# A change to a kernel

A Trainium2 kernel in raw Bass. Each change is traced through the code before it is run; then its result is given, and at the end why.

## The inputs

From the reference program:

~~~python
D_MODEL = 1024
BATCH = 1
SEQ = 128
DEPTH = 2
DEC_BATCH = 1
DEC_SEQ = 256
PAST_LEN = 128
GRID_W = 64
BRANCH_W = 512
N_BRANCH = 4
H_A = 4
DH_A = 128
MLSTM_CHUNK = 128
H_B = 8
DH_B = 64
NA_ROWS = 8
NA_COLS = 16
NA_QCB = 16
NA_KSPAN = 32
H_C = 8
KV_C = 2
DH_C = 64
SWA_WINDOW = 128
SWA_BLK = 128
H_D = 4
DH_D = 64
QBLK = 128
N_GROUPS = 4
EXP_PER_GROUP = 4
N_EXPERTS = N_GROUPS * EXP_PER_GROUP
TOP_K_INNER = 2
D_EXPERT = 256
ROPE_BASE = 10000.0
EPS = 1e-6
IN_SPLITS = (H_A * DH_A, H_A * DH_A, H_A * DH_A, H_A * DH_A, 2 * H_A, 2 * H_A,
             H_B * DH_B, H_B * DH_B, H_B * DH_B,
             H_C * DH_C, KV_C * DH_C, KV_C * DH_C,
             H_D * 2 * DH_D, H_D * 2 * DH_D, H_D * 2 * DH_D,
             N_BRANCH * D_MODEL)
N_IN = sum(IN_SPLITS)
kernel_name = 'hybrid_diffusion_trunk_step'
F32 = jnp.float32
~~~

The reference program's inputs, by name, type and shape:

~~~text
x_prompt: float32 [1, 128, 1024]
x_sample: float32 [1, 256, 1024]
cache_nat_k: float32 [1, 2, 128, 8, 64]
cache_nat_v: float32 [1, 2, 128, 8, 64]
cache_swa_k: float32 [1, 2, 128, 2, 64]
cache_swa_v: float32 [1, 2, 128, 2, 64]
cache_diff_k: float32 [1, 2, 128, 4, 128]
cache_diff_v: float32 [1, 2, 128, 4, 128]
state_mlstm_C: float32 [1, 2, 2, 4, 128, 128]
state_mlstm_n: float32 [1, 2, 2, 4, 128]
state_mlstm_m: float32 [1, 2, 2, 4]
c: float32 [1, 1024]
c_ctx: float32 [1024]
norm_mix: float32 [2, 1024]
norm_ffn: float32 [2, 1024]
norm_final: float32 [1024]
w_mod: float32 [2, 1024, 6144]
b_mod: float32 [2, 6144]
w_in: float32 [2, 1024, 10000]
mlstm_i_bias: float32 [2, 2, 4]
mlstm_f_bias: float32 [2, 2, 4]
mlstm_norm: float32 [2, 512]
nat_rpb: float32 [2, 8, 15, 31]
swa_sink: float32 [2, 8]
diff_lq1: float32 [2, 64]
diff_lk1: float32 [2, 64]
diff_lq2: float32 [2, 64]
diff_lk2: float32 [2, 64]
diff_subln: float32 [2, 128]
w_branch: float32 [2, 4, 512, 1024]
w_out: float32 [2, 1024, 1024]
router_group: float32 [2, 1024, 4]
router_expert: float32 [2, 1024, 16]
w_exp_gate: float32 [2, 16, 1024, 256]
w_exp_up: float32 [2, 16, 1024, 256]
w_exp_down: float32 [2, 16, 256, 1024]
~~~

## The kernel

This version passes the check below. Parts that the changes do not touch are left out, as marked.

~~~python
from contextlib import ExitStack
import numpy as np
import concourse.bass as bass
from concourse import mybir
F32 = mybir.dt.float32
F32R = mybir.dt.float32r
ALU = mybir.AluOpType
ACT = mybir.ActivationFunctionType
AX = mybir.AxisListType.X
P = 128
D = 1024
DEPTH = 2
# ... lines 13 to 15 left out
H_A, DH_A = 4, 128
H_B, DH_B = 8, 64
KV_C = 2
H_D = 4
NEXP, DEXP = 16, 256
KD = D // P
ROOT_D = 32.0
assert ROOT_D ** 2 == D
EPS = 1e-6
NEG = -1e30
CHUNKS = [("proj", s, 512, 4) for s in ("Aq", "Ak", "Av", "Ao", "Cq")]
CHUNKS += [("proj", "Ckv", 256, 2)]
CHUNKS += [("proj", s, 512, 4) for s in ("Bq", "Bk", "Bv", "Dq", "Dk", "Dv")]
for _n in range(4):
    for _h in range(2):
        CHUNKS += [("gate", (_n, _h), 512, 4), ("branch", (_n, _h), 512, 2)]
CHUNKS += [("wout", _h, 512, 4) for _h in range(2)]
CHUNK_NO = {c[1] if c[0] == "proj" else c[:2]: i for i, c in enumerate(CHUNKS)}
GEMM = []
for _c, (_kind, _arg, _w, _nu) in enumerate(CHUNKS):
    GEMM += [(_c, _i, _nu) for _i in range(_nu)]
NG = len(GEMM)
FIRST_UNIT = {}
for _g, (_c, _i, _nu) in enumerate(GEMM):
    if _i == 0:
        FIRST_UNIT[_c] = _g
LAST_UNIT = {c: FIRST_UNIT[c] + CHUNKS[c][3] - 1 for c in FIRST_UNIT}
GRP = 4
NT = GRP + (TILES * P - GRP) // P
OVER = NT - GRP
UNITS = [(_e, _u) for _e in (0, 1) for _u in range(4)] + [(0, 4), (0, 5)]
UNITS += [(_e, _u) for _e in (2, 3) for _u in range(4)]
UNITS += [(_e, _u) for _e in (1, 2, 3) for _u in (4, 5)]
GATED = [UNITS.index((_e, 3)) for _e in range(GRP)]
TURN_HID = (5, 11, 15, 19)
TURN_NEXT = 18
LEAD = 6
assert LEAD <= min(GATED + list(TURN_HID)) + 3
LAST_SEL = 8
ROW = D + GRP
UT = len(UNITS)
NMOD = 6 * KD
MQ = 4
TYPES = "ABCD"
TP = [(ty, w, j) for ty in "ABCD" for w in "qk" for j in range(2 if (ty, w) == ("C", "k") else 4)]
MU = [(0, 0), (1, 1), (0, 2), (1, 2), (0, 1), (1, 0)]
MUPD = [0, 1, 2, 3]
AU = [(ty, t, j) for ty in "BCD" for t in range(TILES) for j in (range(4) if t < 2 else (0, 2))]
NA = len(AU) // 3
ROPE = [("C", "q", 0), ("C", "q", 1), ("C", "k", 0), ("C", "k", 2), ("C", "k", 1),
        ("D", "q", 0), ("D", "q", 1), ("D", "k", 0), ("D", "k", 1)]
ROPE_AFTER = (20, 21, 22, 22, 23, 43, 45, 47, 49)
BIASED = [u for u, (ty, t, j) in enumerate(AU) if ty in "BC" and t < 2]
SMALL = 36
BUSY_RANK, BUSY_PLACE = (0, 14), (0, 28)
NLOG = 20
SELECT_GATES = 4
TABLES = (12, 15)
BUSY_FIRST = (10, 32)
BUSY_BEGIN, BUSY_END, BUSY_GEMM = 6, 20, 10
FOUR = ("T0", "T1", "S0", "S1")
NEXT = 2 * MQ
LATE = NEXT + MQ
OFFRING = [*range(NEXT), *range(LATE, LATE + MQ)]
assert DEPTH == 2
def schedule():
    after = {g: [] for g in range(-1, NG)}
    inner = {}
    def put(g, *steps):
        after[g] += steps
    def put_inside(g, t, *steps):
        inner.setdefault((g, t), []).extend(steps)
    put(0, *(("mod", j) for j in range(NEXT, NEXT + MQ)))
    put(1, ("quad3",))
    put(0, ("dma", "stateC"))
    put(4, ("mgate",))
    put_inside(5, 1, ("mturn",))
    put(5, ("tp", "A", "q", 0), ("tp", "A", "q", 1))
    put(6, ("tp", "A", "q", 2), ("tp", "A", "q", 3), ("mcum",))
    put(9, ("tp", "A", "k", 0), ("tp", "A", "k", 1))
    put(10, ("tp", "A", "k", 2), ("tp", "A", "k", 3))
    for m in range(len(MU)):
        put(11 + 4 * m, ("m1", m))
        put(13 + 4 * m, ("m2", m))
        put(14 + 4 * m, ("m3", m))
    put(LAST_UNIT[CHUNK_NO["Bv"]] + 2, ("dma", "outB"))
    put(LAST_UNIT[CHUNK_NO["Ckv"]] + 2, ("dma", "outC"))
    put(35, ("dma", "loadB"), ("hn", 0))
    put(37, ("hr", 0))
    for i in range(4):
        put(36 + i, ("tp", "B", "q", i), ("tp", "B", "k", i))
    put(LAST_UNIT[CHUNK_NO["Dv"]] + 2, ("dma", "outD"))
    def attention(g, first):
        for i in range(NA + 3):
            at = []
            if 1 <= i < NA + 1:
                at.append(("sn", first + i - 1))
            if i >= 3:
                at.append(("pv", first + i - 3))
            if 2 <= i < NA + 2:
                at.append(("pt", first + i - 2))
            if i < NA:
                at.append(("sc", first + i))
            if first < 2 * NA or i < NA + 1:
                put(g + i, *at)
            elif i == NA + 1:
                put_inside(g + NA + 1, 1, *at)
            else:
                put(g + NA + 1, *at)
        return g + NA + 2
    g = attention(40, 0)
    for i in range(4):
        put(40 + i // 2, ("to", 0, i))
    for at, r in zip(ROPE_AFTER, ROPE):
        put(at, ("rope",) + r)
    for i in range(4):
        put_inside(g - 3 + i // 2, 2, ("tp", "C", "q", i))
# ... lines 133 to 143 left out
    for j in range(16, NMOD):
        q = 36 + j // MQ * MQ + MQ - 1
# ... lines 146 to 180 left out
def mod_block(j):
    if j >= 2 * KD:
        return j
    q, g, i = j // MQ, j // 2 % 2, j % 2
# ... lines 185 to 212 left out
class Signal:
    def __init__(self, handle, name, per_layer, unit=1, credit=0):
        self.handle, self.name, self.per_layer, self.unit, self.credit, self.n = handle, name, per_layer, unit, credit, 0
    def of(self, instruction):
        instruction.then_inc(self.handle, self.unit)
        self.n += 1
    def at(self, layer, index):
        return self.handle, self.value(layer, index)
    def in_tile(self, layer, tile, per_tile, index):
        return self.handle, (layer * NT + tile) * per_tile + (index + 1 + self.credit)
    def value(self, layer, index):
        return layer * (self.per_layer * self.unit) + (index + 1 + self.credit) * self.unit
def program(nc, a, out, counts):
    layers = DEPTH if counts else 1
    ctx = ExitStack()
    with ctx:
# ... lines 229 to 260 left out
        h_sorted = nc.dram_tensor("h_sorted", (NT * P, ROW), F32, kind="Internal").ap()
        g_scratch = nc.dram_tensor("rows_scratch", (4, 16, P), F32, kind="Internal").ap()
        y_sorted = nc.dram_tensor("y_sorted", (NT * P, D), F32, kind="Internal").ap()
# ... lines 264 to 279 left out
        modn = sb("modn", [P, 2, NEXT // 2, 2])
# ... lines 281 to 304 left out
        order = sb("order", [P, 4 + NT + P])
# ... lines 306 to 335 left out
        assert len(home) == NEXT
        lead = nc.alloc_sbuf_tensor_at("lead", [P, 2, D], F32, offset=bhi0_at)
        first_home = home[0:5] + [lead[:, c, :] for c in range(2)] + [gbc[:, 1, :]]
        assert len(first_home) == NEXT
        late_home = more[0:TILES] + [gbc[:, 0, :]]
        assert len(late_home) == MQ
# ... lines 342 to 366 left out
        nx_in = [sg(f"nx_in{q}", 16, credit=MQ) for q in range(NEXT // MQ)]
        nx_pe, nx_act, nxt_pe, nx_dve = (sg("nx_pe", credit=NEXT), sg("nx_act", credit=1), sg("nxt_pe", credit=1),
# ... lines 369 to 464 left out
        def route(dve, need, own, tt, whole_row, rows_low, next_mods, unit_low):
# ... lines 466 to 497 left out
            for t in range(TILES):
                ins = V.tensor_scalar(sel[:, t, :], order[:, 4 + NT:4 + NT + P], cum[:, t, 0:1], gsel[:, t, 0:1],
# ... lines 500 to 531 left out
            rt_dve.of(tt(rw[:, :, 12:13], m2, m1, ALU.subtract))
            unit_low(CONV + 1)
            need(rt_act, 0)
            own(V.tensor_reduce(rw[:, :, 14:15], rw[:, :, 0:4], AX, ALU.add))
            own(V.tensor_scalar(rw[:, :, 15:16], rw[:, :, 4:5], 1.0, None, ALU.add))
            own(tt(rw[:, :, 14:15], rw[:, :, 14:15], rw[:, :, 15:16], ALU.mult))
            own(V.reciprocal(rw[:, :, 15:16], rw[:, :, 14:15]))
            own(tt(sel2, sel2, b4(rw[:, :, 4:5]), ALU.mult))
            own(tt(sel1, sel1, sel2, ALU.add))
            gates_dve.of(tt(hn[:, :, D:ROW], sel1, b4(rw[:, :, 15:16]), ALU.mult))
            unit_low(CONV + 2)
            need(sg_pe, 0)
            q_gate.of(V.tensor_copy(gate[:, :], O[:, 0:GRP]))
            next_mods()
            def tables():
                own(V.tensor_scalar(rw[:, :, 13:14], slot, float(-(NT - 1) * P), None, ALU.add))
                own(V.tensor_scalar(first, order[:, 4:4 + OVER], base[:, 1:2], None, ALU.is_ge))
                for g in (2, 3):
                    own(V.scalar_tensor_tensor(first, order[:, 4:4 + OVER], base[:, g:g + 1], first, ALU.is_ge, ALU.add))
                own(V.tensor_scalar(first, first, float(UT), None, ALU.mult))
                for k in range(UT // RAW):
                    gidx_dve.of(V.tensor_scalar(gidx[:, :].rearrange("p (t k) -> p t k", t=OVER)[:, :, k:k + 1],
                                                first.unsqueeze(2), float(RAW * k), None, ALU.add))
            def last_places():
                for t in range(TILES):
                    ins = V.tensor_scalar(sel[:, t, :], order[:, 4 + NT:4 + NT + P], rw[:, t, 13:14], None, ALU.is_equal)
                sel_dve.of(ins)
            return tables, last_places
        block = ctx.enter_context(nc.Block())
        @block.sync
        def _(sp):
            def next_mod(where, j, layer):
                return sp.dma_start(where, a["units"][layer * NU + RINGN + j])
            for dst, src in ((cond[:, :, :], a["cond"]), (ident[:, :], a["ident"])):
                sp.dma_start(dst, src).then_inc(cond_in, 16)
            for q in range(NEXT // MQ):
                for j in range(MQ * q, MQ * q + MQ):
                    next_mod(first_home[j], j, 0).then_inc(nx_in[q].handle, 16)
                if q == 0:
                    for t in range(TILES):
                        sp.dma_start(x[:, t, :], a["tokens"][t]).then_inc(tokens_in, 16)
            for l in range(layers):
                def need(s, i):
                    sp.wait_ge(s.handle, s.value(l, i))
                gs = [None if s[0] == "mod" else s[1] for s in STREAM]
                def released(p):
                    if p < 0:
                        sp.wait_ge(*e_lo.in_tile(l, 0, UT, p))
                    elif gs[p] is None:
                        sp.wait_ge(*mod_pe.at(l, ORDER[p][1] - NEXT))
                    else:
                        sp.wait_ge(*lo_done.at(l, gs[p]))
                def load(p):
                    w_in[p % RAW].of(sp.dma_start(raw[:, p % RAW, :], a["units"][bass.ds(l * NU + p, 1), :, :]
                                                  .rearrange("a p n -> p (a n)")))
                def layer_of(name, n=1):
                    return a[name][bass.ds(l, 1)]
                pc_in.of(sp.dma_start(pcol[:, :], layer_of("pcol").rearrange("a p n -> p (a n)")))
                for p in range(RAW):
                    released(p - RAW)
                    load(p)
                sp.wait_ge(*layer_end.at(l, -1))
                for i in range(MQ):
                    lq_in.of(sp.dma_start(late_home[i], a["units"][bass.ds(l * NU + (RINGN + NEXT + i), 1), :, :]
                                          .rearrange("a p n -> p (a n)")))
                par_in.of(sp.dma_start(prow[:, :], layer_of("prow").rearrange("a n -> (a n)").partition_broadcast(P)))
                par_in.of(sp.dma_start(small[:, :, :], layer_of("small").rearrange("a p k n -> p (a k) n")))
                p = 0
                for s in SCHEDULE:
                    if s[0] in ("mod", "gemm") and p < RINGN:
                        if p + RAW < RINGN:
                            released(p)
                            load(p + RAW)
                        p += 1
                    elif s == ("dma", "saveX"):
                        sp.wait_ge(tokens_in, 16 * TILES)
                        sp.wait_ge(*layer_end.at(l, -1))
                        x_saved.of(sp.dma_start(a["x_scratch"].rearrange("t p n -> p t n"), x))
                    elif s == ("dma", "stateC"):
                        ct_in.of(sp.dma_start(cT[:, :, 0:DH_A], layer_of("state_C").rearrange("a p h n -> p (a h) n")))
                    elif s == ("experts",):
                        def expert_load(n, block):
                            r = n % RING
                            w = w_more[r] if r < RAW else w_in[r - RAW]
                            w.of(sp.dma_start(
                                expert_raw(n), a["units"][bass.ds(block + (l * NU + len(STREAM) + n % RAW), 1), :, :]
                                .rearrange("a p n -> p (a n)")))
                        def block_at(b):
                            return sp.value_load(gidx[0:1, b:b + 1], min_val=0, max_val=GRP * UT - RAW)
                        def next_layer(j):
                            nx_in[j // MQ].of(next_mod(home[j], j, DEPTH - 1))
                        need(sc_pe, len(AU) - 1)
                        more_layers = l < DEPTH - 1
                        for j in range(3 if more_layers else 0):
                            next_layer(j)
                        need(*unit_done(LAST_UNIT[CHUNK_NO["branch", (3, 1)]]))
                        for j in range(3, 5 if more_layers else 3):
                            next_layer(j)
                        need(mt_pe, 3)
                        need(kv_out["D"], 1)
                        for n in range(TILES):
                            expert_load(n, 0)
                        def last_of(r):
                            return max(p for p in range(RINGN) if p % RAW == r)
                        for j in range(5, NEXT if more_layers else 5):
                            released(last_of(j - 3))
                            next_layer(j)
                        for r in (0, 1, 5) if more_layers else range(RAW):
                            released(last_of(r))
                            expert_load(RAW + r, RAW)
                        need(*evacuated(CHUNK_NO["wout", 1], TILES - 1))
                        sp.wait_ge(*g_out.at(l, 3))
                        load_gate(sp, 3)
                        need(router_dve, WHOLE + TILES - 1)
                        for n in range(TILES, RAW):
                            expert_load(n, 0)
                        if more_layers:
                            need(nx_pe, NEXT - 1)
                            for r in (2, 3, 4):
                                expert_load(RAW + r, RAW)
                        def next_block(i, k, block):
                            for n in range(k * RAW, (k + 1) * RAW):
                                sp.wait_ge(*e_lo.in_tile(l, i, UT, n))
                                expert_load(n, block)
                        with sp.Fori(0, GRP - 1) as i:
# ... lines 657 to 661 left out
                        for i in range(GRP, NT):
# ... lines 663 to 670 left out
            sp.dma_start(qTf[:, 0:D], a["norm_final"].partition_broadcast(P)).then_inc(fin_gain_in, 16)
            for t in range(TILES):
                sp.wait_ge(fin_y_dve, t + 1)
                sp.dma_start(out["tokens"][t], xn[:, t, :]).then_inc(fin_out, 16)
            sp.wait_ge(fin_out, 16 * TILES)
            for s, n in ((kv_out["B"], 2), (kv_out["C"], 2), (kv_out["D"], 2), (m_out, 6), (x_saved, 1), (g_out, 4)):
                sp.wait_ge(s.handle, 16 * n * DEPTH)
        @block.gpsimd
        def _(pool):
# ... lines 680 to 684 left out
            pool.memset(dummy[:, 0:1], 0.0).then_inc(lo_done.handle, RAW)
            pool.memset(dummy[:, 9:10], 0.0).then_inc(e_unit.handle, RAW)
            pool.memset(dummy[:, 10:11], 0.0).then_inc(e_lo.handle, RAW)
            pool.memset(dummy[:, 11:12], 0.0).then_inc(yo_free.handle, 1)
            for l in range(layers):
                chain = [0]
                def need(s, i):
                    pool.wait_ge(s.handle, s.value(l, i))
# ... lines 693 to 711 left out
                for s in SCHEDULE:
# ... lines 713 to 737 left out
                    elif s == ("mgate",):
                        own(pool.memset(zeros, 0.0))
                        carry()
                        for i in range(NT):
                            zero_out.of(pool.dma_start(h_sorted[i * P:(i + 1) * P, :], zeros))
                        zero_out.of(pool.dma_start(y_sorted[(NT - 1) * P:NT * P, :], zeros[:, 0:D]))
# ... lines 744 to 764 left out
                    elif s == ("route",):
                        need(zero_out, NT)
# ... lines 767 to 772 left out
                    elif s == ("experts",):
# ... lines 774 to 776 left out
                        def rows_out(i):
# ... lines 778 to 780 left out
                            pool.wait_ge(y_out.handle, y_out.value(l, 0) + i * 16)
# ... lines 782 to 786 left out
                        if l < DEPTH - 1:
                            pool.wait_ge(*nx_pe.at(l, NEXT - 1))
                        rows_in(1)
                        with pool.Fori(0, NT - 2) as i:
# ... lines 791 to 795 left out
                        pool.wait_ge(*e_hid.in_tile(l, NT - 2, GRP, GRP - 1))
                        gates(NT - 1)
                        rows_out(NT - 2)
                        hs_in.n += NT - 3
                        y_out.n += NT - 3
                        pool.wait_ge(*e_lo.in_tile(l, NT - 1, UT, RING + TILES - 1))
# ... lines 802 to 814 left out
        def _(act):
            act.wait_ge(cond_in, 32)
            nc.scalar.activation(cond_t, cond[:, :, :], ACT.Tanh, scale=0.5).then_inc(cond_act, 1)
            nc.scalar.activation(dummy[:, 1:2], ident[:, 0:1], ACT.Copy).then_inc(hi_done.handle, RAW)
# ... lines 819 to 823 left out
            for l in range(layers):
                chain = [0]
                def need(s, i):
                    act.wait_ge(s.handle, s.value(l, i))
# ... lines 828 to 831 left out
                def split(g):
                    p = POS_OF[g]
                    w = w_in[p % RAW]
                    act.wait_ge(w.handle, w.value(l, p // RAW))
# ... lines 836 to 838 left out
                def high(i, n):
                    r = n % RING
                    w, first = (w_more[r], 0) if r < RAW else (w_in[r - RAW], len(range(r - RAW, RINGN, RAW)))
                    act.wait_ge(w.handle, w.value(l, first + n // RING) + i * (16 * (UT // RING)))
# ... lines 843 to 860 left out
                for s in SCHEDULE:
                    if s[0] == "norm":
# ... lines 863 to 884 left out
                        def late_rows(q):
                            act.wait_ge(*mod_pe.at(l, MQ * q + MQ - 1))
# ... lines 887 to 991 left out
                    elif s[0] == "modv":
                        g = s[1]
                        act.wait_ge(*mod_pe.at(l, KD * g + KD - 1 - NEXT))
# ... lines 995 to 1026 left out
                    elif s[0] == "m3" and MU[s[1]][1] == 2:
# ... lines 1028 to 1032 left out
                        else:
                            need(zero_out, NT)
# ... lines 1035 to 1104 left out
                    elif s == ("route",):
                        if l < DEPTH - 1:
                            act.wait_ge(*nx_pe.at(l, NEXT - 1))
# ... lines 1108 to 1110 left out
                    elif s == ("experts",):
                        def one_tile(i, last, first=False):
                            def silu(e):
                                act.wait_ge(*e_unit.in_tile(l, i, UT, GATED[e]))
                                e_silu.of(nc.scalar.activation(gact[:, e % 2, :], G[:, e % 2, 0:DEXP], ACT.Silu))
                            def turned_hid(e):
                                act.wait_ge(*e_pt.in_tile(l, i, GRP, e))
                                e_hh.of(nc.scalar.activation(ehi[:, :, e % 2 * P:(e % 2 + 1) * P], T[:, 0, 0:2 * P]
                                                             .rearrange("p (f n) -> p f n", f=2), ACT.Copy))
                            for n in range(3, UT):
                                if n - 3 in GATED:
                                    silu(GATED.index(n - 3))
                                high(i, n)
                                if n == CONV + 1 and first:
                                    act.wait_ge(*rt_dve.at(l, 0))
                                    rt_act.of(nc.scalar.activation(rw[:, :, 0:5], rw[:, :, 8:13], ACT.Exp))
                                if n - 3 in TURN_HID:
                                    turned_hid(TURN_HID.index(n - 3))
                                if n - 3 == TURN_NEXT and not last:
                                    rows_high(0, i + 1)
                                    rows_high(1, i + 1)
                                if n - 3 == LAST_SEL and last:
                                    need(last_selT, 0)
                                    last_act.of(nc.scalar.activation(selT, O[:, 0:384], ACT.Copy))
                            if not last:
                                for n in range(UT, UT + 3):
                                    high(i, n)
                            act.wait_ge(*e_unit.in_tile(l, i, UT, UT - 1))
                            act.wait_ge(*yo_free.in_tile(l, i, 1, -1))
                            if last:
                                last_act.of(nc.scalar.activation(yo[:, 0:512], S[:, 0, :], ACT.Copy))
                                yo_act.of(nc.scalar.activation(yo[:, 512:D], S[:, 1, :], ACT.Copy))
                            else:
                                yo_act.of(nc.scalar.activation(yo[:, :].rearrange("p (h n) -> p h n", h=2), S[:, :, :], ACT.Copy))
                        for i in range(NT):
                            one_tile(i, i == NT - 1, i == 0)
            for t in range(TILES):
                act.wait_ge(layer_end.handle, TILES * DEPTH + t + 1)
# ... lines 1149 to 1152 left out
        def _(pe):
            pe.wait_ge(cond_in, 32)
            nc.tensor.transpose(T[:, 0, 0:P], ident[:, :], ident[:, :]).then_inc(unit_pe.handle, CONV)
            pe.wait_ge(start_dve, 1)
            pe.wait_ge(cond_dve, 2)
            def next_quad(q, where, signal, ks=range(KD)):
                for k in ks:
                    for i in range(MQ):
                        mm = nc.tensor.matmul(G[32 * i:32 * i + 32, 0, P * q:P * (q + 1)], cond[:, k, :],
                                              where[MQ * q + i][:, k * P:(k + 1) * P], start=(k == 0), stop=(k == KD - 1))
# ... lines 1163 to 1168 left out
            for q in range(NEXT // MQ):
                for _ in range(BUSY_FIRST[q]):
                    nc.tensor.matmul(S[:, 0, 0:P], ident[:, :], ident[:, :], start=True, stop=True)
                pe.wait_ge(nx_in[q].handle, 16 * MQ)
                next_quad(q, first_home, lambda mm: mm.then_inc(nx_pe.handle, 1))
            pe.wait_ge(nx_act.handle, 1)
            next_turned().then_inc(nxt_pe.handle, 1)
            pe.wait_ge(nx_dve.handle, 1)
            for l in range(layers):
                passed = {}
                def need(s, i):
                    if i > passed.get(s.name, -1):
                        passed[s.name] = i
                        pe.wait_ge(s.handle, s.value(l, i))
# ... lines 1183 to 1195 left out
                def quad(q, ks=range(KD)):
                    need(nx_in[q], MQ - 1)
# ... lines 1198 to 1238 left out
                for s in SCHEDULE:
                    if s[0] == "mod":
# ... lines 1241 to 1245 left out
                        pe.wait_ge(w.handle, w.value(l, p // RAW))
                        if j % MQ == 0:
                            free("O")
                        if j % MQ < MQ - 1:
                            continue
                        late = j < LATE
                        c0 = 0 if late else 256 + P * (j % KD // MQ)
                        for k in range(KD):
                            for q in range(MQ):
                                mm = nc.tensor.matmul(O[32 * q:32 * q + 32, c0:c0 + P], cond[:, k, :],
                                                      raw[:, MODPOS[j - MQ + 1 + q] % RAW, k * P:(k + 1) * P],
# ... lines 1257 to 1261 left out
                    elif s == ("quad3",):
                        need(lq_in, MQ - 1)
                        free("O")
                        for k in range(KD):
                            for i in range(MQ):
# ... lines 1267 to 1562 left out
                    elif s == ("experts",):
# ... lines 1564 to 1581 left out
                            e_unit.of(mm)
                        def turn_hid(i, e):
                            pe.wait_ge(*e_hid.in_tile(l, i, GRP, e))
                            pe.wait_ge(*e_hl.in_tile(l, i, GRP, e - 1))
                            for f in range(2):
                                mm = nc.tensor.transpose(T[:, 0, f * P:(f + 1) * P], hid[:, e % 2, f * P:(f + 1) * P],
                                                         ident[:, :])
                            e_pt.of(mm)
                        def turn(i):
                            pe.wait_ge(hs_in.handle, hs_in.value(l, 0) + (i - 1) * 16)
                            for hf in range(2):
                                for c in range(4):
                                    mm = nc.tensor.transpose((T[:, 1, :], G[:, 2, :])[hf][:, c * P:(c + 1) * P],
                                                             hs[:, (4 * hf + c) * P:(4 * hf + c + 1) * P], ident[:, :])
                                q_t.of(mm)
                        def one_tile(i, last, first=False):
                            pe.wait_ge(*q_lo.in_tile(l, i, 2, 0))
                            for n, (e, u) in enumerate(UNITS):
                                if (e, u) == (0, 2):
                                    pe.wait_ge(*q_lo.in_tile(l, i, 2, 1))
                                if u == 0:
                                    pe.wait_ge(*e_hid.in_tile(l, i, GRP, e - 2))
                                if u == 4:
                                    pe.wait_ge(*e_hl.in_tile(l, i, GRP, e))
                                    if e == 0:
                                        pe.wait_ge(*yo_act.in_tile(l, i, 1, -1))
                                if u < 4:
                                    gate_up(i, e, u)
                                else:
                                    down(i, e, u - 4)
                                if n == SELECT_GATES and first:
                                    need(gates_dve, 0)
                                    for t in range(TILES):
                                        mm = nc.tensor.matmul(O[:, 0:GRP], sel[:, t, :], hn[:, t, D:ROW],
                                                              start=(t == 0), stop=(t == TILES - 1))
                                    sg_pe.of(mm)
                                if n in TURN_HID:
                                    turn_hid(i, TURN_HID.index(n))
                                if n == TURN_NEXT and not last:
                                    turn(i + 1)
                                if n == LAST_SEL and last:
                                    need(sel_dve, 1)
                                    for t in range(TILES):
                                        mm = nc.tensor.transpose(O[:, t * P:(t + 1) * P], sel[:, t, :], ident[:, :])
                                    last_selT.of(mm)
                        free("T1", "S0", "S1", "O")
                        need(*evacuated(CHUNK_NO["wout", 1], 2))
                        need(router_dve, WHOLE + TILES - 1)
                        need(sel_dve, 0)
                        for hf in range(2):
                            for c in range(4):
                                for t in range(TILES):
                                    mm = nc.tensor.matmul((T[:, 1, :], G[:, 2, :])[hf][:, c * P:(c + 1) * P],
                                                          hn[:, t, (4 * hf + c) * P:(4 * hf + c + 1) * P], sel[:, t, :],
                                                          start=(t == 0), stop=(t == TILES - 1))
                            q_t.of(mm)
                        if l < DEPTH - 1:
                            turned()
                        one_tile(0, False, True)
                        with pe.Fori(1, NT - 1) as i:
                            one_tile(i, False)
                        one_tile(NT - 1, True)
                        def back_to_tokens(t, hf, **flags):
                            return nc.tensor.matmul(last_bank(t, hf), selT[:, t * P:(t + 1) * P], yo[:, hf * 512:(hf + 1) * 512],
                                                    **flags)
                        need(last_act, 0)
                        need(y_in[1], 0)
                        nc.tensor.matmul(last_bank(1, 0), ident[:, :], yacc[:, 1, 0:512], start=True, stop=False)
                        need(last_act, 1)
                        back_to_tokens(0, 0, start=True, stop=True)
                        pe.wait_ge(*yo_act.in_tile(l, NT - 1, 1, 0))
                        last_pe.of(back_to_tokens(0, 1, start=True, stop=True))
                        nc.tensor.matmul(last_bank(1, 1), ident[:, :], yacc[:, 1, 512:D], start=True, stop=False)
                        back_to_tokens(1, 0, start=False, stop=True)
                        last_pe.of(back_to_tokens(1, 1, start=False, stop=True))
                        need(y_in[2], 0)
                        for hf in range(2):
                            nc.tensor.matmul(last_bank(2, hf), ident[:, :], yacc[:, 2, hf * 512:(hf + 1) * 512],
                                             start=True, stop=False)
                            mm = back_to_tokens(2, hf, start=False, stop=True)
                        last_pe.of(mm)
                        keep_busy(S[:, 0, 0:P], BUSY_END)
        @block.vector
        def _(dve):
            dve.wait_ge(cond_act, 1)
            nc.vector.scalar_tensor_tensor(cond_t, cond_t, 1.0, cond[:, :, :], ALU.add, ALU.mult)\
                .then_inc(cond_dve, 1)
            dve.wait_ge(cond_dve, 1)
            nc.vector.tensor_scalar(cond[:, :, :], cond_t, 0.5, None, ALU.mult).then_inc(cond_dve, 1)
            nc.vector.memset(dummy[:, 2:3], 0.0).then_inc(layer_end.handle, TILES)
            nc.vector.memset(dummy[:, 4:5], 0.0).then_inc(e_hid.handle, 2)
            nc.vector.memset(dummy[:, 5:6], 0.0).then_inc(e_hl.handle, 1)
            nc.vector.memset(dummy[:, 6:7], 0.0).then_inc(yo_act.handle, 1)
            dve.wait_ge(start_dve, 8)
            def quad_cols(block):
                return block.rearrange("p (g e c) -> p g e c", g=2, e=2)[:, :, :, 0:2]
            def next_cols():
                for q in range(NEXT // MQ):
                    ins = nc.vector.tensor_copy(modn[:, :, 2 * q:2 * q + 2, :], quad_cols(T[:, 0, q * P:(q + 1) * P]))
                return ins
            dve.wait_ge(nx_pe.handle, NEXT)
            nc.vector.tensor_copy(mrow, G[:, 0, 0:2 * P]).then_inc(nx_act.handle, 1)
            dve.wait_ge(nxt_pe.handle, 1)
            next_cols().then_inc(nx_dve.handle, 1)
            for l in range(layers):
                chain = [0]
                def need(s, i):
                    dve.wait_ge(s.handle, s.value(l, i))
                def own(*instructions):
                    for ins in instructions:
                        dve_ord.of(ins)
                        chain[0] += 1
                    dve.wait_ge(*dve_ord.at(l, chain[0] - 1))
                V = nc.vector
                def tt(o, i0, i1, op):
                    return V.tensor_tensor(o, i0, i1, op)
                def heads(ap):
                    return ap.rearrange("p (h n) -> p h n", h=4)
                def wide(col4):
                    return col4.unsqueeze(2).to_broadcast([P, 4, P])
# ... lines 1702 to 1708 left out
                def late_cols(q):
                    k0 = NEXT // 2 + 2 * q
# ... lines 1711 to 1719 left out
                def unit_low(i, n):
                    dve.wait_ge(hi_done.handle, hi_done.value(l, NG + n) + i * UT)
# ... lines 1722 to 1734 left out
                for s in SCHEDULE:
# ... lines 1736 to 1758 left out
                    elif s[0] == "norm":
# ... lines 1760 to 1779 left out
                        own(tt(modc[:, 0:2, 0:NEXT // 2, :], modn[:, :, :, :], first_bias(0, NEXT // 2), ALU.add))
                        gains(1, PC_NMIX, 0, NEXT // 2)
# ... lines 1782 to 2035 left out
                                                      ALU.add))
                    elif s[0] == "hr":
                        i = s[1]
                        y = slot["AD"[i] + "q"]
                        if i == 0:
                            dve.wait_ge(*tanh_act.at(l, 0))
                            own(*(V.scalar_tensor_tensor(o, o, 1.0, row("anorm"), ALU.add, ALU.mult)
                                  for o in (slot["Ao"][:, t, :] for t in range(TILES))))
                        dve.wait_ge(*hr_pool.at(l, i))
                        for t in range(TILES):
                            if i == 0:
                                o = slot["Ao"][:, t, :]
                                own(tt(heads(y[:, t, :]), heads(y[:, t, :]), wide(st[:, 3 + 4 * t:7 + 4 * t]), ALU.mult))
                                hn_dve.of(tt(y[:, t, :], y[:, t, :], o, ALU.mult))
                            else:
                                own(tt(heads(y[:, t, :]), heads(y[:, t, :]), wide(st[:, 3 + 4 * t:7 + 4 * t]), ALU.mult))
                                hn_dve.of(tt(heads(y[:, t, :]), heads(y[:, t, :]),
                                             row("subln").unsqueeze(1).to_broadcast([P, 4, P]), ALU.mult))
                    elif s[0] == "to":
                        i, j = s[1:]
                        dve.wait_ge(*th_act.at(l, 4 * i + j))
                        tl_dve.of(tt(blo[0][:, j, :], psum(rows_bank(i, j))[:, 0:384], bhi[0][:, j, :].bitcast(F32),
                                     ALU.subtract))
                    elif s[0] == "mt":
                        c = s[1]
                        dve.wait_ge(*mh_act.at(l, c))
                        ml_dve.of(V.scalar_tensor_tensor(hlo[:, c, :], psum(FOUR[c % 4])[:, 0:384], 0.5, hhi[:, c, :].bitcast(F32),
                                                         ALU.mult, ALU.subtract))
                    elif s == ("route",):
                        finish_route = route(dve, need, own, tt, whole_row, lambda hf: rows_low(hf, 0), next_mods,
                                       lambda n: unit_low(0, n))
                    elif s == ("experts",):
                        def one_tile(i, last, first=False):
                            def hidden(e):
                                dve.wait_ge(*e_silu.in_tile(l, i, GRP, e))
                                ga_, b = gact[:, e % 2, :], G[:, e % 2, :]
                                if e == 0:
                                    dve.wait_ge(*q_gate.in_tile(l, i, 1, 0))
                                e_hid.of(V.scalar_tensor_tensor(hid[:, e % 2, :], ga_, gate[:, e:e + 1], b[:, DEXP:],
                                                                ALU.mult, ALU.mult))
                            def turned_hid(e):
                                dve.wait_ge(*e_hh.in_tile(l, i, GRP, e))
                                part = slice(e % 2 * P, (e % 2 + 1) * P)
                                e_hl.of(tt(elo[:, :, part], T[:, 0, 0:2 * P].rearrange("p (f n) -> p f n", f=2),
                                           ehi[:, :, part].bitcast(F32), ALU.subtract))
                            for n in range(LEAD, UT):
                                if n - 3 in GATED:
                                    hidden(GATED.index(n - 3))
                                unit_low(i, n)
                                if n in TABLES and first:
                                    finish_route[TABLES.index(n)]()
                                if n - 3 in TURN_HID:
                                    turned_hid(TURN_HID.index(n - 3))
                                if n - 3 == TURN_NEXT and not last:
                                    rows_low(0, i + 1)
                                    rows_low(1, i + 1)
                            for n in range(UT, UT + LEAD) if not last else ():
                                unit_low(i, n)
                        one_tile(0, False, True)
                        with dve.Fori(1, NT - 1) as i:
                            one_tile(i, False)
                        one_tile(NT - 1, True)
                    elif s == ("end",):
                        dve.wait_ge(*g_in.at(l, 3))
                        dve.wait_ge(*m_out.at(l, 5))
                        for t in range(TILES):
                            halves = [slice(hf * 512, (hf + 1) * 512) for hf in range(2)]
                            dve.wait_ge(*y_in[t].at(l, 0))
                            need(last_pe, t)
                            if t:
                                own(*(tt(yacc[:, t, h], last_bank(t, hf), gbc[:, t // 2, h], ALU.mult)
                                      for hf, h in enumerate(halves)))
                            else:
                                own(*(tt(yacc[:, t, h], yacc[:, t, h], last_bank(t, hf), ALU.add)
                                      for hf, h in enumerate(halves)))
                                own(tt(yacc[:, t, :], yacc[:, t, :], gbc[:, t // 2, :], ALU.mult))
                            layer_end.of(tt(x[:, t, :], x[:, t, :], yacc[:, t, :], ALU.add))
            dve.wait_ge(fin_gain_in, 16)
            for t in range(TILES):
                dve.wait_ge(fin_rstd_pool, 2 * t + 2)
                nc.vector.scalar_tensor_tensor(xn[:, t, :], x[:, t, :], st[:, t:t + 1], qTf[:, 0:D], ALU.mult, ALU.mult)\
                    .then_inc(fin_y_dve, 1)
        return {k: v.n for k, v in signals.items()}
def _constants():
    i = np.arange(P)
    f = np.float32
    tri = np.stack([i[:, None] <= i[None, :], i[:, None] >= i[None, :]], 1).astype(f)
    cmask = np.stack([np.where(i[None, :] <= i[:, None], 0, NEG), np.where(i[None, :] >= i[:, None], 0, NEG)], 1).astype(f)
    nf = DH_B // 4
    inv = (10000.0 ** (-np.arange(nf, dtype=f) / f(nf))).astype(f)
    t = np.arange(T_LAT)
    ang = np.stack([(t // GRID_W).astype(f)[:, None] * inv, (t % GRID_W).astype(f)[:, None] * inv], 1)
    cos, sin = np.cos(ang), np.sin(ang)
    rope = np.concatenate([np.stack([cos, cos], 2).reshape(T_LAT, 64), sin.reshape(T_LAT, 32)], 1)
    rope = rope.reshape(2, P, 96).transpose(1, 0, 2).astype(f)
    k = np.arange(T_LAT)
    window = np.where(np.abs(k[None, :] - k[:, None]) <= 128, 0, NEG).reshape(2, P, T_LAT).astype(f)
    return {"ident": np.eye(P, dtype=f), "tri": tri, "cmask": cmask, "rope": rope, "swa_mask": window,
            "order": np.tile(np.concatenate([[4, 3, 2, 1], 128 * np.arange(NT), 1 + np.arange(P)]).astype(f), (P, 1))}
def _windows(rpb):
    L, H = rpb.shape[:2]
    rows = T_LAT // GRID_W
    out = np.full((L, H, rows, GRID_W, rows, GRID_W), NEG, np.float32)
    for r in range(rows):
        for c in range(GRID_W):
            lo = min(max(c - 8, 0), GRID_W - 16)
            out[:, :, r, c, :, lo:lo + 16] = rpb[:, :, 7 - r:7 - r + rows, lo - c + 15:lo - c + 31]
    return out.reshape(L, 4, 2, 2, P, T_LAT).transpose(0, 3, 1, 4, 2, 5).reshape(L * 8, P, 2, T_LAT)
def _stream(i):
    units = np.empty((DEPTH, NU, P, 1024), np.float32)
    o = {}
    at = 0
    for name, n in (("Aq", 512), ("Ak", 512), ("Av", 512), ("Ao", 512), ("gates", 16), ("Bq", 512), ("Bk", 512), ("Bv", 512),
                    ("Cq", 512), ("Ckv", 256), ("Dq", 512), ("Dk", 512), ("Dv", 512), ("gt", 4 * D)):
        o[name] = at
        at += n
    def put(dst, w, k, cols):
        n = cols.stop - cols.start
        for j, kk in enumerate(k):
            dst[:, :, j * n:(j + 1) * n] = w[:, kk * P:(kk + 1) * P, cols]
# ... lines 2156 to 2247 left out
~~~

## The check

Each version is built for the chip and then run in the instruction-level simulator with its race detector on. The run must end, and the outputs must be finite and agree with the reference within bounds. A version can fail by a data race, a semaphore race, a deadlock, NaN or inf, wrong values, a read of memory that it has not written, or a refusal by the build. The simulator fills memory that was never written with NaN and refuses most reads of bytes that still belong to an earlier tile. The race detector takes semaphore waits and drains, with what follows from them, as order. Queue order serves between TensorE's matmuls and transposes, except in the row-tile case below; on another engine it does not order a compute instruction's write after an earlier compute instruction's read, whatever the distance. It also counts as data races, when nothing orders them, two engines on one PSUM bank and 32-partition quadrant, reads included; two matmuls from different row tiles of one tiling mode into one bank and quadrant; and two Pool instructions in which different Q7 cores both read or both write the same 16 partitions, the cores being counted from each operand's start partition. A wait on an engine's compute instruction covers its earlier compute instructions. Most reads of SBUF or PSUM bytes last written under another tensor's name are refused, padding included.

## Change 1, to the kernel above

~~~diff
--- before.py
+++ after.py
@@ -71,7 +71,7 @@
 NLOG = 20
 SELECT_GATES = 4
 TABLES = (12, 15)
-BUSY_FIRST = (10, 32)
+BUSY_FIRST = (10, 20)
 BUSY_BEGIN, BUSY_END, BUSY_GEMM = 6, 20, 10
 FOUR = ("T0", "T1", "S0", "S1")
 NEXT = 2 * MQ
@@ -587,6 +587,8 @@
                 def layer_of(name, n=1):
                     return a[name][bass.ds(l, 1)]
                 pc_in.of(sp.dma_start(pcol[:, :], layer_of("pcol").rearrange("a p n -> p (a n)")))
+                if l == 0:
+                    sp.wait_ge(nx_in[NEXT // MQ - 1].handle, 16 * MQ // 2)
                 for p in range(RAW):
                     released(p - RAW)
                     load(p)
~~~

### Trace

1. Hunk 1 changes `BUSY_FIRST` from `(10, 32)` to `(10, 20)`. It is read by PE in `for _ in range(BUSY_FIRST[q])`, a run of identity matmuls into `S[:, 0, 0:P]`. Hunk 2 adds on SP, in layer 0 only, `sp.wait_ge(nx_in[NEXT // MQ - 1].handle, 16 * MQ // 2)`, placed after the `pcol` load and before the first `RAW` loads. It touches one semaphore and no buffer.

2. Hunk 1 by hand. For q=0 there are 10 matmuls, as before; for q=1 there are 20 instead of 32. Each reads `ident` after `pe.wait_ge(cond_in, 32)` and writes the same S columns with `start=True, stop=True`. None carries `then_inc`, so no semaphore count moves. Does anyone read that product? In the printed prologue, Vector reads `G[:, 0, 0:2 * P]` and T, not S. The next step, `pe.wait_ge(nx_in[q].handle, 16 * MQ)`, still gates `next_quad` at the full 64. Twelve fewer matmuls remove time only, and no ordering rested on their duration.

3. Numbers of hunk 2. `MQ` is 4 and `NEXT = 2 * MQ` is 8, so `NEXT // MQ - 1` is 1 and the semaphore is `nx_in[1]`. The target is `16 * MQ // 2`, that is 64 // 2 = 32. `nx_in` has two entries, so the index is legal.

4. Who increments `nx_in[1]`? The prologue runs `for j in range(MQ * q, MQ * q + MQ)`; with q=1 it issues j=4, 5, 6, 7, each with `.then_inc(nx_in[q].handle, 16)`. Destinations are `first_home[4]` to `first_home[7]`. The total before layer 1 is 64. The layer 1 refills through `next_layer(j)` come later on the same SP queue, inside `("experts",)`.

5. Can the wait hang? The four DMAs are issued by SP itself before the wait, none is preceded by a wait in the printed prologue, and their destinations need no consumer to release them. The count reaches 64, and 32 is passed. PE neither consumes nor clears this count, so there is no cycle. The loads behind the wait begin later, but nothing that makes these four transfers finish depends on them.

6. Which increments meet 32? All four DMAs are in flight together: no wait stands between j=4 and j=7. If they finished in issue order, 4 and 5 would meet it. Does SP's queue give that order? The Trainium skill's DMA page says completion is not FIFO per issuing engine, and that DMAs through the same engine are not ordered; only the full increment shows a landing. Thus pairs (4,5), (6,7), (4,7) and others can all supply 32. On the chip even partial counts from all four can add to 32. This is a wait that different increments can meet.

7. Does an added line order the pairs? The only line between the four issues and the wait that could is the `pcol` load, which has its own semaphore `pc_in` and waits on nothing. The q=0 group and the tokens go to `nx_in[0]` and `tokens_in`. Nothing closes the ambiguity.

8. Are the neighbouring shared semaphores waited on in the same partial way? `cond_in` gets two DMAs and is waited at 32; `tokens_in` is waited at `16 * TILES`; PE waits `nx_in[q]` at `16 * MQ`; `zero_out` gets NT + 1 increments and is waited at index NT; `lq_in` at `MQ - 1`. These are all full counts, where every contributor is required. The new threshold is the only printed one that stops midway through a group of concurrent DMAs.

9. Does any data depend on the halfway count? The loads after it write `raw` slots, still preceded by `released(p - RAW)`, with `e_lo` credit for negative positions. The `first_home` readers keep their own full waits. So values and memory order are untouched: no data race, NaN or wrong value follows. In layer 1 the branch `if l == 0` is skipped, so the later counts and credits stay as they were. The new wait increments nothing, so the `Signal` counts agree.

10. Weighing. The busy-matmul cut is harmless. The new wait is harmless to the data but takes 32 of 64 from four unordered DMA completions, on every schedule and at the very start of layer 0. The check counts a wait that different increments can meet as a failure even when it serves only as a throttle. The remaining doubt is whether the detector treats one queue's equal DMAs as ordered; the skill's account speaks against that. Forecast: a semaphore race on `nx_in[1]`.

Verdict before the run: it fails with a semaphore race (chance of passing: 12 in 100).

### Result

The version failed with a semaphore race.

~~~text
SemaphoreRace: SP (I-78) waits for semaphore $124 nx_in1 >= 32, which can be met by SP (I-72) (incremented it to 16), SP (I-73) (incremented it to 32) and also by SP (I-74) (incremented it to 48), SP (I-75) (incremented it to 64): on hardware the wait may pass after either.
~~~

## Trying a fix

Step 6 found this fault: SP's wait on `nx_in1` for 32 can be met by I-72 and I-73 or by I-74 and I-75, the four DMAs of the second quad. The repair tried here counts all four, hence 64, keeping the throttle and the shorter `BUSY_FIRST`.

~~~diff
--- before.py
+++ after.py
@@ -589,5 +589,5 @@
                 pc_in.of(sp.dma_start(pcol[:, :], layer_of("pcol").rearrange("a p n -> p (a n)")))
                 if l == 0:
-                    sp.wait_ge(nx_in[NEXT // MQ - 1].handle, 16 * MQ // 2)
+                    sp.wait_ge(nx_in[NEXT // MQ - 1].handle, 16 * MQ)
                 for p in range(RAW):
                     released(p - RAW)
~~~

At 64 every one of the four prologue increments is required, so no choice among them remains. The layer 1 increments of `nx_in[1]` are issued by SP after this wait, so they are ordered after it. The four DMAs are already issued before the wait and wait on nothing printed, so no deadlock follows. Counts and buffers stay unchanged. The small remaining risk is a second fault hidden behind the first, perhaps in a left-out line. Chance of passing: 95 in 100.

The patched version passed the check.

The run confirms that a full count of 64 on `nx_in[1]` leaves the detector no choice to report; the patched version was not run on a chip. The patch cures the fault and keeps both the throttle and the shorter `BUSY_FIRST`. It gives up the halfway release: the first `RAW` loads in layer 0 can no longer overlap the last transfers of the quad. The printed lines show no second place to mend.

## Why change 1 failed

The rule that a wait which different increments can meet is a fault comes from the check. Before the change, the printed waits on this semaphore asked for full counts, such as PE's `pe.wait_ge(nx_in[q].handle, 16 * MQ)`.

A chip would not be harmed by the halfway wait (not run). It only delays what SP issues after it, and PE's wait still holds the readers. An early pass changes timing only.

The trace in hindsight. The forecast was right, by the right cause. Steps 6 and 7 decided it.

Step 4 is false in "The total before layer 1 is 64". That is the total when the new wait is issued. In layer 0's `("experts",)` branch, `next_layer(j)` for j = 4 to 7 adds another 4 × 16, so 128 are issued before layer 1 begins; `credit=MQ` stands for the prologue's 64 of them. The slip does not touch the finding, since the added wait runs only at `l == 0`, before those refills. For the same reason the patched version's 64 is the full sum issued before its wait.

The result settles the doubt in step 10: the detector does not treat the increments of these four DMAs of one queue as ordered for this wait.

To carry over. When an added wait or throttle uses a semaphore shared by several DMAs, list the increments that its threshold does not count. It is enough that each is ordered after the wait, or after the increments that the wait counts. DMAs in flight together have no such order among them, even when all come from one queue; a threshold that takes in all of them leaves no choice among them.
